# A change to a kernel

A Trainium2 kernel in raw Bass. Each change is traced through the code before it is run; then its result is given, and at the end why.

## The inputs

From the reference program:

~~~python
D_MODEL = 1024
BATCH = 1
SEQ = 256
DEPTH = 1
GRID_W = 64
CTX_LEN = 256
N_MOD = 6
NORM_EPS = 1e-6
MIX_WIDTH = D_MODEL
RET_HEADS = 4
RET_WIDTH = MIX_WIDTH // 2
RET_DV = RET_WIDTH // RET_HEADS
RET_DK = RET_DV // 2
RET_CHUNK = 128
DIFF_HEADS = 4
DIFF_WIDTH = MIX_WIDTH - RET_WIDTH
DIFF_DV = DIFF_WIDTH // DIFF_HEADS
DIFF_D = DIFF_DV // 2
Q_BLOCK = 128
ROPE_DIM = RET_DK
ROPE_BASE = 10000.0
RET_QK_COLS = RET_HEADS * RET_DK
IN_SPLITS = (RET_QK_COLS, 2 * RET_QK_COLS, 2 * RET_QK_COLS + RET_WIDTH, 2 * RET_QK_COLS + 2 * RET_WIDTH, 2 * RET_QK_COLS + 2 * RET_WIDTH + DIFF_WIDTH, 2 * RET_QK_COLS + 2 * RET_WIDTH + 2 * DIFF_WIDTH)
IN_COLS = 2 * RET_QK_COLS + 2 * RET_WIDTH + 3 * DIFF_WIDTH
PEER_HEADS = 8
PEER_NKEYS = 128
PEER_N_EXPERTS = PEER_NKEYS * PEER_NKEYS
PEER_QDIM = 256
PEER_HALF = PEER_QDIM // 2
PEER_TOPK = 16
PEER_BLOCK = 128
D_PLE = 256
D_MIX = 2 * D_MODEL
GM_WIDTH = D_MIX // 2
GM_HEADS = 8
GM_HEAD_DIM = GM_WIDTH // GM_HEADS
def setup_inputs(seed=0):
    out = dict(first_inputs(seed))
    for name, value in second_inputs(seed + 1).items():
        if name != "x":
            out[name + "_2"] = value
    return out
def setup_inputs(seed=0):
    import zlib
    import numpy as np
    out = dict(_drawn_inputs(seed))
    spreads = {}
    factors = {'norm1_g': 8.0,
     'norm2_g': 8.0,
     'ret_norm_g': 8.0,
     'diff_qk_norm_g': 8.0,
     'diff_lambda': 5.666,
     'diff_norm_g': 31.422,
     'peer_w_query': 3.233,
     'peer_sub_keys': 3.243,
     'peer_u': 3.617,
     'peer_v': 3.233,
     'gm_ln_g_2': 91.11,
     'gm_ln_b_2': 200.0,
     'conv_b_2': 29.878,
     'ple_norm_2': 200.0,
     'ple_b_gate_2': 200.0,
     'ffn1_norm_2': 8.0,
     'mix_norm_2': 4.573,
     'gm_b_s_2': 28.2,
     'gm_out_norm_2': 8.0,
     'dt_bias_2': 3.046,
     'a_log_2': 4.511,
     'd_skip_2': 52.971,
     'ssm_norm_2': 8.0,
     'ffn2_norm_2': 8.0,
     'p_2': 2.884,
     'ple_w_gate_2': 4.152,
     'ple_w_proj_2': 2.893}
    for name, (base, spread) in spreads.items():
        noise = np.random.default_rng([zlib.crc32(name.encode()), seed]).standard_normal(out[name].shape)
        drawn = base * np.exp(spread * noise) if base else spread * noise
        out[name] = __import__('jax').numpy.asarray(drawn.astype(out[name].dtype))
    for name, factor in factors.items():
        out[name] = (out[name] * factor).astype(out[name].dtype)
    return out
~~~

## The kernel

This version passes the check below. Parts that the changes do not touch are left out, as marked.

~~~python
from contextlib import ExitStack
import numpy as np
import concourse.bass as bass
from concourse import mybir
F32 = mybir.dt.float32
F32R = mybir.dt.float32r
BF16 = mybir.dt.bfloat16
U32 = mybir.dt.uint32
ALU = mybir.AluOpType
ACT = mybir.ActivationFunctionType
AXX = mybir.AxisListType.X
MUL, ADD, SUB, MAX, MIN, EQ = ALU.mult, ALU.add, ALU.subtract, ALU.max, ALU.min, ALU.is_equal
# ... lines 13 to 17 left out
HF = CH // 2
NH = 4
AHEAD = 3
# ... lines 21 to 29 left out
def offsets(spec):
    at, out = 0, {}
# ... lines 32 to 36 left out
ROFF, NROW = offsets(ROWS)
# ... lines 38 to 41 left out
    def wait_ge(self, sem, value):
        if self.passed.get(sem.name, 0) < value:
            self.passed[sem.name] = value
            self.e.wait_ge(sem, value)
# ... lines 46 to 48 left out
    def did(self, ins, sem=None):
        sem = self.own if sem is None else sem
        self.given[sem.name] = self.given.get(sem.name, 0) + 1
        self.prev = (sem, self.given[sem.name])
        return ins.then_inc(sem, 1)
def bc(ap, axis, n):
    a = ap.unsqueeze(axis)
# ... lines 56 to 63 stand in the diff
    j = h - (2 * NU - NG)
    return range(16 * j // NG, 16 * (j + 1) // NG) if j >= 0 else range(0)
PEER_U, PEER_V = {}, {}
def peer_order():
    order = [("u", c) for c in range(NU)]
# ... lines 69 to 72 left out
    return order
for _n, (_k, _c) in enumerate(peer_order()):
    (PEER_U if _k == "u" else PEER_V)[_c] = U_PEER + 2 * _n
def ffn_at(base, c):
# ... lines 77 to 168 stand in the diff
    while n < min(split + AHEAD + (u in ORD), len(SPLIT)):
        needed = range(u, 2 * (SPLIT[n] // 2 - NRAW) + 2)
        if any(w < U_OUT1 and HALVES[w][0] == "mod" for w in needed):
# ... lines 172 to 174 left out
REACH = [reach(u) if u <= U_OUT1 else min(ORD[u] + AHEAD + 1, len(SPLIT)) for u in range(U_END)]
def win_tables():
    evac, n = {}, 0
# ... lines 178 to 187 left out
    bank = win_bank(p, i)
    return max([WIN_EVAC[q, j] for q in range(p) for j in tiles_of(GROUPS[q]) if win_bank(q, j) == bank], default=0)
# ... lines 190 to 196 stand in the diff
def turned_at(j, i, k):
    return 16 * j + 8 * i + k + 1
# ... lines 199 to 205 stand in the diff
            return es.enter_context(nc.sbuf_tensor(name, [128, *shape], dt))
        def sem(name):
            return es.enter_context(nc.semaphore(name))
        PB = [es.enter_context(nc.psum_tensor(f"pb{i}", [128, 512], F32)) for i in range(8)]
# ... lines 210 to 212 left out
        HX = sb("HX", 2, 8, 256, dt=F32R)
        HC = sb("HC", 2, 8, 256, dt=F32R)
        cols = sb("cols", NCOL)
        rows = sb("rows", NROW)
        x = sb("x", 2, 1024)
        x_keep = nc.dram_tensor("x_keep", (128, 2048), F32).ap()
        modT = sb("modT", 48, 2)
        sm = sb("sm", 64)
        fsc = sb("fsc", 3, 256)
        AW = 26000
        ar = sb("ar", AW)
        def col(name):
            return cols[:, COFF[name][0]:COFF[name][1]]
# ... lines 226 to 228 left out
        class Arena:
            def __init__(self, at=0):
                self.at = at
            def get(self, *shape, dt=None):
                n = 1
                for s in shape:
                    n *= s
                v = ar[:, self.at:self.at + n]
                self.at += n
                assert self.at <= AW, self.at
                if dt is not None:
                    v = v.bitcast(dt)
                if len(shape) == 2:
                    v = v.rearrange("p (a b) -> p a b", a=shape[0])
                if len(shape) == 3:
# ... lines 244 to 250 stand in the diff
                                              sem("s_keys"))
        s_std = sem("s_std")
        s_tr, s_f, s_fh, s_fl = sem("s_tr"), sem("s_f"), sem("s_fh"), sem("s_fl")
        s_nd, s_nt, s_nf, s_nh, s_nl, s_eps = (sem("s_nd"), sem("s_nt"), sem("s_nf"), sem("s_nh"), sem("s_nl"),
                                               sem("s_eps"))
        s_t0 = sem("s_t0")
# ... lines 257 to 262 stand in the diff
            sem("s_win"), sem("s_wev"), sem("s_sqk"), sem("s_qn"), sem("s_qs"), sem("s_qk"), sem("s_rk"), sem("s_ht"),
# ... lines 264 to 290 left out
        def landed(u):
            n = u // 2
            return s_raw[n % NRAW], 16 * (n // NRAW + 1)
# ... lines 294 to 297 left out
        def used(u):
            return ORD[u] + 1
        def read(u):
# ... lines 301 to 307 stand in the diff
            pair = (w_hi[:, ORD[u] % NH, :], w_lo[:, ORD[u] % NH, :])
            return pair if pat is None else [p.rearrange(pat, **kw) for p in pair]
        a1 = Arena()
        ctx = a1.get(2, 1024)
# ... lines 312 to 314 left out
        msk = a1.get(4, 1024)
        kTd = a1.get(4, 512)
        PT = a1.get(2, 1024)
        yv = a1.get(2, 1024)
        dist = a1.get(4, 512)
# ... lines 320 to 327 left out
        crow_ctx, scr, junk = msk[:, 0, :], msk[:, 1, :], msk[:, 2, :]
# ... lines 329 to 336 left out
        rs = sm[:, 58:62]
        epsc = sm[:, 56:57]
        part, root_ = sb_[:, 0:2], sb_[:, 2:4]
# ... lines 340 to 346 stand in the diff
        s1, s2 = yv[:, 0, 0:512], yv[:, 1, 0:512]
        r8 = sa[:, 0:8]
        sqk = [PT[:, 0, 0:512], PT[:, 0, 512:1024]]
        dg4 = PT[:, 1, 0:512].rearrange("p (i t) -> p i t", i=4)
# ... lines 351 to 367 left out
        S = a5.get(16, 128)
# ... lines 369 to 471 left out
        def hl(k, i):
            return [HX[:, s_, k, i * 128:(i + 1) * 128] for s_ in range(2)]
        def cl(k, i):
            return [cat[k // 8][:, s_, k % 8, i * 128:(i + 1) * 128] for s_ in range(2)]
# ... lines 476 to 486 stand in the diff
            k = n - TB_U
            H_ = cat[k // 8]
            return H_[:, 0, k % 8, :], H_[:, 1, k % 8, :], col("catg")[:, k:k + 1], None
# ... lines 490 to 501 left out
        def bank_of(n):
            for first, banks in ((TB_Y, (4, 5, 6, 7)), (TB_U, (4, 5, 6, 7)), (TB_RET, (4, 5)),
                                 (TB_DIFF, (6, 7))):
                if n >= first:
# ... lines 506 to 523 stand in the diff
                    e.dma_start(skeep, keys_d).then_inc(s_keys, 16)
                if n == U_QUERY // 2 + 4:
                    e.wait_ge(s_res, result(N_PEER, 1, 1))
                    e.dma_start(x_keep, x[:, :, :].rearrange("p i d -> p (i d)")).then_inc(s_xkeep, 16)
# ... lines 528 to 533 stand in the diff
                e.dma_start(raw[:, n % NRAW, :], wall[n]).then_inc(s_raw[n % NRAW], 16)
            for i in range(2):
                for hf in range(2):
                    s_ = slice(hf * 512, (hf + 1) * 512)
                    e.wait_ge(s_fin, 2 * i + hf + 1)
                    e.dma_start(out_d[i * 128:(i + 1) * 128, s_], gt[:, i, s_]).then_inc(s_out, 16)
            e.wait_ge(s_out, 64)
        def tensor_program(e):
            t = Engine(e, s_used)
            def mm(o, l, r, start, stop):
                return e.matmul(o, l, r, start=start, stop=stop, skip_group_check=True)
# ... lines 545 to 548 left out
            def block(n, src, nt=2):
                b, old = bank_of(n)
                if old is not None:
                    t.wait_ge(s_fl, old + 1)
                for i in range(nt):
                    ins = e.transpose(PB[b][:, i * 128:(i + 1) * 128], src(i), ident)
                t.did(ins, s_tr)
            def mod_block(n):
                u = HALF_OF["mod", n]
# ... lines 558 to 583 stand in the diff
                    i0 = (i % 2) * 128
                    for kk in range(2):
                        k = 2 * hh + kk
                        ins = mm3(o, [src[:, s_, k, i0:i0 + 128] for s_ in range(2)], [v_[:, kk, c0:512] for v_ in wv],
# ... lines 588 to 592 left out
            def head_turn(bank, srcs):
                for j, s_ in enumerate(srcs):
                    ins = e.transpose(PB[bank][:, j * 128:(j + 1) * 128], s_, ident)
                t.did(ins, s_ht)
            for name, n, *more in FRONT:
# ... lines 598 to 616 stand in the diff
# ... lines 617 to 725 left out
            def row_of(first, ones, dg, banks):
                for k in range(8):
                    yield
                    t.wait_ge(s_dg, first + k + 1)
                    t.did(mm(PB[banks[k // 4]][:, (k % 4) * 128:(k % 4 + 1) * 128], ones, dg[:, k % 2, :], True, True),
                          s_row)
            def row1():
                t.wait_ge(s_ones, 1)
                t.wait_ge(s_fl, TB_RET)
# ... lines 735 to 970 left out
            def y_blocks():
                t.wait_ge(s_yn, 4)
                t.wait_ge(s_fl, TB_Y)
# ... lines 974 to 989 left out
        def scalar_program(e):
            a = Engine(e, s_a)
            made = 0
            def act(out, in_, func, scale=1.0, bias=None, acc=None, sig=None, free=False):
                if not free:
                    a.settle()
                kw = {} if bias is None else {"bias": bias}
# ... lines 997 to 1005 stand in the diff
                        a.wait_ge(s_used, made - NH + 1)
                    act(w_hi[:, made % NH, :], raw_half(w), ACT.Copy, sig=s_hi)
                    made += 1
            def high(n):
                hi, _, gain, shift = block_of(n)
                if shift is None:
# ... lines 1012 to 1018 stand in the diff
                act(t1, t1, ACT.Exp, scale=-1.0, sig=s_spa)
                a.wait_ge(s_sp, 2 * n + 2)
                act(t3, t2, ACT.Ln, sig=s_spa)
            def halves_squared(j, i, scr_):
                for hf in range(2):
                    a.wait_ge(s_res, result(j, i, hf))
                    act(scr_, x[:, i, hf * 512:(hf + 1) * 512], ACT.Square, scale=1.0 / 32,
                        acc=rs[:, 2 * i + hf:2 * i + hf + 1])
# ... lines 1027 to 1032 left out
            def highs(j, i, ks=range(8)):
                for k in ks:
                    if j == N_PEER:
                        if k % 2:
# ... lines 1037 to 1039 left out
                            act(scaled4[:, k % 4, :], norm_bank(j, i, k), ACT.Identity, scale=G2[:, k:k + 1],
                                bias=modT[:, 24 + k, 0:1])
# ... lines 1042 to 1065 left out
            a.wait_ge(s_cols, 16)
            act(c2, c2, ACT.Silu, sig=s_c2)
# ... lines 1068 to 1078 stand in the diff
                if name == "gammas":
# ... lines 1080 to 1092 stand in the diff
                    for i in tiles_of(g):
# ... lines 1094 to 1098 left out
                        src = PB[2][:, 256 * (i == 2):256 + 256 * (i == 2)] if narrow else PB[i][:, :]
# ... lines 1100 to 1119 left out
                elif name == "score":
# ... lines 1121 to 1123 left out
                    for p in range(2):
                        m_ = mx[:, 2 * r + p:2 * r + p + 1]
                        a.wait_ge(s_mx, 2 * n + p + 1)
                        act(E[r][p], PB[4 + p][:, :], ACT.Exp, scale=qpos[:, i, 2 * h + p:2 * h + p + 1], bias=m_,
                            acc=sums[:, 2 * r + p:2 * r + p + 1], sig=s_ex)
# ... lines 1129 to 1136 left out
                elif name == "mask":
                    lf, lb = lg[:, n:n + 1], lg[:, 4 + n:5 + n]
                    a.wait_ge(s_dist, 16)
                    a.wait_ge(s_mk, 2 * n + 1)
                    act(msk[:, n, 0:512], mtmp[0], ACT.Exp)
                    act(msk[:, n, 512:1024], dist[:, 2, :], ACT.Exp, scale=lf)
                    if n:
                        a.wait_ge(s_mk, 2 * n)
# ... lines 1145 to 1170 left out
            for c in range(8):
                for m in range(2):
                    ahead(U_QUERY + 2 * c + m)
                a.wait_ge(s_used, used(U_QUERY + 2 * c + 1))
# ... lines 1175 to 1227 left out
            def ffn(base, n0):
                def gate_up(c):
# ... lines 1230 to 1232 left out
                    a.wait_ge(s_used, used(at[0] + 1))
# ... lines 1234 to 1303 left out
            for gi, (dst, f) in enumerate([(m_v, ACT.Gelu), (m_v, ACT.Gelu), (m_u, ACT.Gelu), (m_u, ACT.Gelu),
# ... lines 1305 to 1310 left out
                a.wait_ge(s_used, used(U_IN2 + 4 * gi + 3))
# ... lines 1312 to 1351 left out
        def vector_program(e):
            v = Engine(e, s_v)
            made = 0
            def tt(out, a_, b_, op, sig=None, free=False):
                if not free:
                    v.settle()
                v.did(e.tensor_tensor(out, a_, b_, op), sig)
            def ts(out, a_, c0, c1=None, op0=MUL, op1=None, sig=None):
                v.settle()
                if op1 is None:
                    v.did(e.tensor_scalar(out, a_, c0, None, op0), sig)
                else:
                    v.did(e.tensor_scalar(out, a_, c0, c1, op0, op1), sig)
            def stt(out, a_, s_, b_, op0=MUL, op1=ADD, sig=None, free=False):
                if not free:
                    v.settle()
                v.did(e.scalar_tensor_tensor(out, a_, s_, b_, op0, op1), sig)
# ... lines 1369 to 1374 left out
            def rcp(out, a_, sig=None):
                v.settle()
                v.did(e.reciprocal(out, a_), sig)
            def ahead(u):
                nonlocal made
                while made < REACH[u]:
                    w = SPLIT[made]
                    if w not in LO_POOL:
                        v.wait_ge(s_hi, made + 1)
                        tt(w_lo[:, made % NH, :], raw_half(w), w_hi[:, made % NH, :].bitcast(F32), SUB, sig=s_lov)
                    made += 1
# ... lines 1386 to 1392 stand in the diff
                hi, lo, gain, shift = block_of(n)
                if shift is None:
                    stt(lo, block_bank(n), gain, hi.bitcast(F32), MUL, SUB, sig=s_fl, free=True)
                else:
                    tt(lo, fsc[:, n % 3, :], hi.bitcast(F32), SUB, sig=s_fl, free=True)
            def blocks(first, n):
                for k in range(n):
                    scaled(first + k)
                    if k:
                        low(first + k - 1)
                    yield
                low(first + n - 1)
            def turn(first, n):
                for _ in blocks(first, n):
                    pass
            def softplus(n, out, a_, t1, t2, t3, sign):
# ... lines 1409 to 1416 left out
                tt(t2, t2, out, ADD)
                rcp(t2, t2)
                tt(t3, t3, t2, MUL)
                tt(t3, t3, t1, MUL)
# ... lines 1421 to 1427 stand in the diff
                def difference(k):
# ... lines 1429 to 1444 left out
            def norm(j, last, add):
# ... lines 1446 to 1457 left out
                else:
# ... lines 1459 to 1461 left out
                    norm_lows(j, 0, range(4, 8))
# ... lines 1463 to 1480 stand in the diff
                red(r_, heads8(sqk[n % 2]))
                ts(r_, r_, 1.0 / 64, EPS, MUL, ADD, sig=s_qn)
                g_ = qkg[:, 0:64] if n < 2 else qkg[:, 64:128]
                tt(heads8(ap), heads8(ap), bc(g_, 1, 8), MUL)
# ... lines 1485 to 1491 left out
            def rope(ap, i, sig):
# ... lines 1493 to 1512 left out
            def maxima(n):
                i, h, r = n // 4, n % 4, n % 2
                for p in range(2):
# ... lines 1516 to 1518 left out
                    ts(m_, m_, qneg[:, i, 2 * h + p:2 * h + p + 1], sig=s_mx)
            def mean_squares(ysq, i, c0, at):
                y_ = yv[:, i, c0:c0 + 512]
# ... lines 1522 to 1537 stand in the diff
                    softplus(0, lg, row("logit"), sa[:, 0:8], sb_[:, 0:8], sc[:, 0:8], -1)
                    ts(lg, lg, -1.0, sig=s_lg)
# ... lines 1540 to 1544 left out
                    tt(lam, sa[:, 0:1], sa[:, 1:2], SUB)
# ... lines 1546 to 1563 stand in the diff
                    v.wait_ge(s_wev, group_done(3 if n < 2 else 4))
                    unit(n, pj(n, 1536, 2048) if n < 2 else pj(n - 2, 2048, 2560))
                elif name == "rope":
                    if n < 2:
                        rope(pj(n, 1536, 2048), n, s_qk)
                    elif n < 4:
                        rope(pj(n - 2, 2048, 2560), n - 2, s_qk)
                    else:
# ... lines 1572 to 1578 stand in the diff
                    maxima(n)
                elif name == "turn" and n == 7:
                    combine(7)
                elif name == "mask":
                    lf, lb = lg[:, n:n + 1], lg[:, 4 + n:5 + n]
                    v.wait_ge(s_dist, 16)
                    ts(mtmp[0], dist[:, 1, :], lb)
                    stt(mtmp[0], dist[:, 0, :], lf, mtmp[0], sig=s_mk)
                    v.wait_ge(s_mka, n + 1)
# ... lines 1588 to 1621 left out
            def row_of(first, colap, dst, dg, banks):
                for k in range(8):
                    if k >= 2 or first:
                        v.wait_ge(s_row, first + max(k - 1, 0))
                    ts(dg[:, k % 2, :], ident, colap(k), sig=s_dg)
                    yield
                v.wait_ge(s_row, first + 8)
# ... lines 1629 to 1638 left out
            steps = row_of(0, lambda k: modT[:, 16 + k, 0:1], gate, dg1, [6, 7])
            for k in range(1, 4):
# ... lines 1641 to 1650 stand in the diff
                    c_ = slice(8 * half_, 8 * half_ + 8)
                    v.settle()
                    for vals, idx, src in jobs:
# ... lines 1654 to 1786 left out
            def ffn(base, n0):
                def gate_up(c):
# ... lines 1789 to 1793 left out
                    v.wait_ge(s_used, used(at[1] + 1))
# ... lines 1795 to 1817 left out
            for c in range(6):
                for m in range(2):
                    ahead(U_XBC + 2 * c + m)
                v.wait_ge(s_used, used(U_XBC + 2 * c + 1))
# ... lines 1822 to 1948 left out
            for i in range(2):
                for g_ in range(2):
                    s_ = slice(g_ * 512, (g_ + 1) * 512)
# ... lines 1952 to 1958 left out
            def added(i):
# ... lines 1960 to 1968 left out
            def gates(i):
                for hf in range(2):
                    s_ = slice(hf * 512, (hf + 1) * 512)
                    tt(gt[:, i, s_], PB[GT_BANK[2 * i + hf]][:, :], big2[:, s_], ADD, sig=s_gt, free=True)
            def gated_rows(i):
                for hf in range(2):
                    s_ = slice(hf * 512, (hf + 1) * 512)
                    v.wait_ge(s_sg2, 2 * i + hf + 1)
# ... lines 1977 to 1983 stand in the diff
                    stt(gt[:, i, s_], x[:, i, s_], root_[:, i:i + 1], big2[:, 1024 + hf * 512:1536 + hf * 512], MUL, MUL,
                        sig=s_fin)
            v.wait_ge(s_t0, N_END + 1)
            gates(0)
            gated_rows(0)
            v.wait_ge(s_used, used(U_PLEG + 7))
# ... lines 1990 to 1993 left out
        def gpsimd_program(e):
            p = Engine(e, s_p)
            made = 0
            def ahead(u):
                nonlocal made
                while made < REACH[u]:
                    w = SPLIT[made]
                    if w in LO_POOL:
                        if w in (U_PEER + 7, U_PEER + 20):
                            p.wait_ge(*LOW[w - 1])
                        p.wait_ge(s_hi, made + 1)
                        p.settle()
                        p.did(e.tensor_tensor(w_lo[:, made % NH, :], raw_half(w),
                                              w_hi[:, made % NH, :].bitcast(F32), SUB), s_lop)
                    made += 1
# ... lines 2009 to 2016 left out
            e.dma_start(big[:, 0:2048], bigrows_d[0:2048].partition_broadcast(128)).then_inc(s_big, 16)
            e.dma_start(gw, gws_d.rearrange("p (h t) -> p h t", h=8)).then_inc(s_gw, 16)
# ... lines 2019 to 2025 left out
            e.dma_start(big2, bigrows_d[2048:4096].partition_broadcast(128)).then_inc(s_big, 16)
            e.dma_start(pT, pT_d.rearrange("p (k t) -> p k t", k=2)).then_inc(s_pt, 16)
# ... lines 2028 to 2043 left out
def kernel(**inputs):
# ... lines 2045 to 2058 left out
    wr = a["w_mod"][0].T.reshape(48, 128, HF)
# ... lines 2060 to 2075 left out
    wall = np.concatenate(chunks)
# ... lines 2077 to 2079 left out
    quarter = 16
# ... lines 2081 to 2107 left out
    dist = np.stack([np.maximum(d, 0), np.maximum(-d, 0), d + 256, 256 - d]).astype(f)
    dist = dist.reshape(4, 2, 128, 256).transpose(2, 0, 1, 3).reshape(128, 2048)
    pT = a["p_2"][0, 0].T.reshape(2, 128, 256).transpose(1, 0, 2).reshape(128, 512)
# ... lines 2111 to 2117 stand in the diff
    aps = [nc.dram_tensor(f"in_{k}", v.shape, F32, kind="ExternalInput").ap() for k, v in arrays.items()]
    out = nc.dram_tensor("out", (256, 1024), F32, kind="ExternalOutput").ap()
    program(nc, *aps, out, wall.shape[0])
    res = run(nc, [{f"in_{k}": v for k, v in arrays.items()}], core_ids=[0])
    return res.results[0]["out"].reshape(1, 256, 1024)
~~~

## The check

Each version is built for the chip and then run in the instruction-level simulator with its race detector on. The run must end, and the outputs must be finite and agree with the reference within bounds. A version can fail by a data race, a semaphore race, a deadlock, NaN or inf, wrong values, a read of memory that it has not written, or a refusal by the build. The simulator fills memory that was never written with NaN and refuses most reads of bytes that still belong to an earlier tile.

## Change 1, to the kernel above

~~~diff
--- before.py
+++ after.py
@@ -56,8 +56,8 @@
     shape = list(a.shape)
     shape[axis] = n
     return a.broadcast_to(shape)
-U_FRONT, U_OUT1, U_QUERY, U_PEER = 0, 72, 80, 96
-U_FFN1, U_XBC, U_IN2, U_OUT2, U_FFN2, U_PLEP, U_PLEG, U_END = 352, 418, 430, 454, 470, 536, 538, 546
+U_FRONT, U_OUT1, U_QUERY, U_PEER = 0, 40, 48, 64
+U_FFN1, U_XBC, U_IN2, U_OUT2, U_FFN2, U_PLEP, U_PLEG, U_END = 320, 386, 398, 422, 438, 504, 506, 514
 NU = 26
 NG = 22
 def blocks_after(h):
@@ -77,92 +77,108 @@
     gate = base if c == 0 else base + 4 + 6 * (c - 1)
     down = base + 8 + 6 * c if c < 10 else base + 64
     return gate, gate + 2, down
-LO_POOL = (set(range(84, 96 + 5)) | set(range(96 + 7, 96 + 12))
-           | set(range(96 + 20, 96 + 25))
-           | set(range(421, 457)))
+LO_POOL = (set(range(U_QUERY, U_PEER + 5)) | set(range(U_PEER + 7, U_PEER + 12))
+           | set(range(U_PEER + 20, U_PEER + 25))
+           | set(range(U_XBC + 3, U_OUT2 + 3)))
 GROUPS = [3, 4, 5, 0, 1, 2]
 def tiles_of(g):
     return [0, 1] if g in (2, 3) else [0, 1, 2, 3]
-MOD_PE = range(6)
-EARLY = [6, 0, 7, 1, 8, 9, 2, 10, 3, 11, 12, 4, 13, 5, 14, 15]
+MOD_PE = [8, 9, 10, 11, 12, 14]
+NMOD = 16
 def front_steps():
     steps = []
-    def mods(a, b):
-        steps.extend(("mod", n) for n in range(a, b))
+    def mods(*ns):
+        steps.extend(("mod", n) for n in ns)
     def win(p, h, *more):
         steps.append(("win", p, h))
         steps.extend(more)
-    for n in EARLY[:8]:
-        mods(n, n + 1)
-    steps.append(("diag", 0))
-    for n in EARLY[8:]:
-        mods(n, n + 1)
-    steps.extend([("xturn", 0), ("gain", 0)])
-    win(0, 0, ("cturn", 0))
-    win(0, 1, ("cturn", 1), ("cturn", 2), ("ctx", 0), ("ctx", 1))
-    win(0, 2, ("cturn", 3), ("ctx", 2), ("ctx", 3))
-    win(0, 3, ("evac", 0), ("ctx", 4), ("ctx", 5))
-    win(1, 0, ("ctx", 6), ("ctx", 7), ("square", 0))
-    mods(16, 18)
-    win(1, 1, ("square", 1), ("unit", 0))
-    mods(18, 19)
-    win(1, 2, ("rope", 0), ("unit", 1), ("gammas", 0))
-    mods(19, 20)
-    win(1, 3, ("evac", 1), ("rope", 1))
-    mods(20, 22)
+    mods(0, 8, 1, 9)
+    steps.extend([("diag", 0), ("xturn", 0)])
+    mods(2)
+    steps.extend([("diag", 1), ("cturn", 0), ("gain", 0), ("rows", 0)])
+    mods(10, 3, 11)
+    steps.extend([("xturn", 1), ("cturn", 1), ("gain", 1), ("rows", 1)])
+    win(0, 0)
+    mods(4, 12, 5, 13)
+    steps.extend([("xturn", 2), ("cturn", 2), ("gain", 2), ("rows", 2)])
+    win(0, 1)
+    mods(6, 14, 7, 15)
+    steps.extend([("xturn", 3), ("cturn", 3), ("gain", 3), ("rows", 3)])
+    win(0, 2)
+    win(0, 3, ("evac", 0))
+    mods(16, 17)
+    win(1, 0, ("square", 0), ("square", 1), ("unit", 0))
+    mods(18)
+    win(1, 1, ("rope", 0), ("unit", 1))
+    mods(19)
+    win(1, 2, ("rope", 1))
+    mods(20, 21)
+    win(1, 3, ("evac", 1), ("gammas", 0))
     win(2, 0, ("square", 2), ("square", 3), ("unit", 2), ("qturn", 0), ("qturn", 1))
-    mods(22, 23)
+    mods(22)
     win(2, 1, ("rope", 2), ("unit", 3), ("qturn", 2), ("qturn", 3))
-    mods(23, 24)
+    mods(23)
     win(2, 2, ("rope", 3), ("square", 4), ("unit", 4))
+    mods(24)
     win(2, 3, ("evac", 2), ("square", 5), ("unit", 5))
+    mods(25)
     win(3, 0, ("kturn", 0), ("kturn", 1))
-    mods(24, 26)
+    mods(26, 27)
     win(3, 1, ("kturn", 2), ("kturn", 3), ("score", 0))
-    mods(26, 27)
+    mods(28)
     win(3, 2, ("score", 1), ("turn", 0))
-    mods(27, 28)
+    mods(29)
     steps.extend([("score", 2), ("weigh", 0), ("turn", 1)])
     win(3, 3, ("evac", 3), ("score", 3), ("weigh", 1), ("turn", 2))
-    mods(28, 30)
+    mods(30, 31)
     steps.extend([("score", 4), ("weigh", 2), ("turn", 3)])
-    win(4, 0, ("score", 5), ("weigh", 3), ("turn", 4), ("mask", 0))
-    mods(30, 31)
+    win(4, 0, ("score", 5), ("weigh", 3), ("turn", 4))
+    mods(32, 33)
     win(4, 1, ("score", 6), ("weigh", 4), ("turn", 5), ("rope", 4))
-    mods(31, 32)
+    mods(34, 35)
     win(4, 2, ("score", 7), ("weigh", 5), ("turn", 6), ("rope", 5))
-    mods(32, 33)
-    win(4, 3, ("evac", 4), ("weigh", 6), ("turn", 7), ("mask", 1))
-    mods(33, 34)
-    win(5, 0, ("rturn", 0), ("weigh", 7), ("mask", 2))
-    win(5, 1, ("rturn", 1), ("mask", 3))
-    mods(34, 36)
-    win(5, 2, ("rscore", 0), ("dnorm", 0))
-    mods(36, 38)
+    mods(36, 37)
+    win(4, 3, ("evac", 4), ("weigh", 6), ("turn", 7))
+    mods(38, 39)
+    win(5, 0, ("rturn", 0), ("weigh", 7), ("mask", 0), ("mask", 1))
+    win(5, 1, ("rturn", 1), ("mask", 2))
+    win(5, 2, ("rscore", 0), ("mask", 3), ("dnorm", 0))
     win(5, 3, ("evac", 5), ("rscore", 1), ("rweigh", 0))
-    mods(38, 40)
-    steps.extend([("added", 1), ("rscore", 2), ("rweigh", 1)])
-    mods(40, 42)
-    steps.extend([("rscore", 3), ("rweigh", 2)])
-    mods(42, 43)
-    steps.extend([("rweigh", 3), ("dblocks", 0)])
-    mods(43, 48)
-    steps.extend([("rnorm", 0), ("added", 2)])
+    steps.extend([("rscore", 2), ("rweigh", 1), ("added", 1)])
+    steps.extend([("rscore", 3), ("rweigh", 2), ("rweigh", 3), ("dblocks", 0), ("rnorm", 0)])
     return steps
 FRONT = front_steps()
-def front_halves():
-    order = [s for s in FRONT if s[0] in ("mod", "win")]
-    first = [s for s in order if s[:2] == ("win", 0)]
-    rest = [s for s in order if s not in first]
-    at = rest.index(("mod", EARLY[12]))
-    return rest[:at] + first + rest[at:]
-HALVES = front_halves()
+HALVES = [s for s in FRONT if s[0] == "win" or (s[0] == "mod" and s[1] < NMOD)]
 assert len(HALVES) == U_OUT1
 HALF_OF = {s: u for u, s in enumerate(HALVES)}
 SPLIT = [u for u in range(U_END) if u >= U_OUT1 or HALVES[u][0] == "win"]
 ORD = {u: n for n, u in enumerate(SPLIT)}
-LO_POOL |= {HALF_OF["win", p, h] for p in (0, 3, 4, 5) for h in range(4)} | set(range(U_QUERY, U_QUERY + 4))
-MOD_V = [s[1] for s in HALVES if s[0] == "mod" and s[1] not in MOD_PE]
+LO_POOL |= {HALF_OF["win", p, h] for p in (0, 3, 4, 5) for h in range(4)}
+GATE2 = range(40, 48)
+MOD_V = [s[1] for s in FRONT if s[0] == "mod" and s[1] not in MOD_PE] + list(GATE2)
+def mod_slot(n):
+    return (n % 4, (n - NMOD) // 4) if n < GATE2[0] else (4 + n % 2, (n - GATE2[0]) // 2)
+def mod_issue():
+    at, u = {}, 0
+    for s in FRONT:
+        if s in HALF_OF:
+            u = HALF_OF[s]
+        elif s[0] == "mod" or s[0] == "mask":
+            at[s] = u
+    for n in GATE2:
+        at["mod", n] = U_OUT1 + (n - GATE2[0]) // 2
+    out, chunk = {}, 0
+    for n in range(NMOD, 48):
+        if n < NMOD + 4:
+            before = HALF_OF["win", 0, 2]
+        elif n in GATE2[:2]:
+            before = at["mask", 3]
+        else:
+            before = at["mod", n - (2 if n in GATE2 else 4)]
+        chunk = max(chunk, (before + 9) // 2)
+        out.setdefault(chunk, []).append(n)
+    return out
+MOD_ISSUE = mod_issue()
 def reach(u):
     split = sum(1 for w in SPLIT if w < u)
     n = split
@@ -190,7 +206,7 @@
 def group_done(g):
     p = GROUPS.index(g)
     return max(WIN_EVAC[p, i] for i in tiles_of(g))
-TB_X, TB_CTX, TB_DIFF, TB_RET, TB_U, TB_Y = 0, 8, 16, 20, 24, 32
+TB_DIFF, TB_RET, TB_U, TB_Y = 16, 20, 24, 32
 N_PEER, N_F1, N_MIX, N_F2, N_PLE, N_END = range(6)
 def result(j, i, half):
     return 4 * j + 2 * i + half + 1
@@ -199,7 +215,7 @@
 def bank_turned(j, i, k):
     return turned_at(j, i, k if i else 7 if j == N_PEER else k // 4 * 4 + 3)
 CTX_AT = {0: -256, 1: 256 - 512, 4: 768 - 2048, 5: 1280 - 2560}
-def program(nc, wall, keys_d, cols_d, rows_d, bigrows_d, crow_d, dist_d, x_d, ctx_d, pT_d, gws_d, out_d, n_chunks):
+def program(nc, wall, keys_d, cols_d, rows_d, bigrows_d, crow_d, wmod_d, dist_d, x_d, ctx_d, pT_d, gws_d, out_d, n_chunks):
     assert n_chunks * 2 == U_END
     with ExitStack() as es:
         def sb(name, *shape, dt=F32):
@@ -244,7 +260,7 @@
                     v = v.rearrange("p (a b c) -> p a b c", a=shape[0], b=shape[1])
                 return v
         s_v, s_a, s_p = sem("s_v"), sem("s_a"), sem("s_p")
-        s_rows, s_cols, s_x, s_dist = sem("s_rows"), sem("s_cols"), sem("s_x"), sem("s_dist")
+        s_rows, s_cols, s_x, s_ctx, s_dist = sem("s_rows"), sem("s_cols"), sem("s_x"), sem("s_ctx"), sem("s_dist")
         s_big, s_gw, s_pt, s_out = sem("s_big"), sem("s_gw"), sem("s_pt"), sem("s_out")
         s_raw = [sem(f"s_raw{i}") for i in range(NRAW)]
         s_hi, s_lov, s_lop, s_used, s_keys = (sem("s_hi"), sem("s_lov"), sem("s_lop"), sem("s_used"),
@@ -257,6 +273,7 @@
         s_xkeep, s_xback = sem("s_xkeep"), sem("s_xback")
         s_res = sem("s_res")
         s_sp, s_spa, s_lg, s_lam, s_lama = sem("s_sp"), sem("s_spa"), sem("s_lg"), sem("s_lam"), sem("s_lama")
+        s_rawm = [sem(f"s_rawm{i}") for i in range(6)]
         s_crow, s_c2, s_modu, s_modv, s_mod = sem("s_crow"), sem("s_c2"), sem("s_modu"), sem("s_modv"), sem("s_mod")
         s_mk, s_mka = sem("s_mk"), sem("s_mka")
         s_win, s_wev, s_sqk, s_qn, s_qs, s_qk, s_rk, s_ht, s_heads = (
@@ -301,7 +318,9 @@
             if u in ORD:
                 return LOW[u]
             n = HALVES[u][1]
-            return (s_modu, MOD_PE.index(n) + 1) if n in MOD_PE else (s_modv, MOD_V.index(n) + 1)
+            return (s_modu, MOD_PE.index(n) + 1) if n in MOD_PE else summed(n)
+        def summed(n):
+            return s_modv, MOD_V.index(n) + 1
         def raw_half(u):
             return raw[:, (u // 2) % NRAW, (u % 2) * HF:(u % 2 + 1) * HF]
         def parts(u, pat=None, **kw):
@@ -340,7 +359,8 @@
         dgn = fsc[:, 2, :].rearrange("p (i t) -> p i t", i=2)
         c2 = col("c2")
         c2v = c2.rearrange("p (k j) -> p k j", j=2)
-        pm = PB[3][:, 0:96].rearrange("p (n j) -> p n j", j=2)
+        pm = [PB[6 + b][:, 0:12].rearrange("p (n j) -> p n j", j=2) for b in range(2)]
+        mod_raw = [msk[:, h, :] for h in range(4)] + [dist[:, 2 * h:2 * h + 2, :].rearrange("p a b -> p (a b)") for h in range(2)]
         G1 = sc[:, 0:16].rearrange("p (k j) -> p k j", j=2)
         G2 = sa[:, 0:8]
         qkg = row("qkg")
@@ -476,11 +496,10 @@
         def y_block(i, k):
             return yv[:, i, k * 128:(k + 1) * 128]
         def block_of(n):
-            if n < TB_CTX:
-                return HX[:, 0, n, :], HX[:, 1, n, :], G1[:, n, 0:1], modT[:, n, 0:1]
             if n < TB_DIFF:
-                k = n - TB_CTX
-                return HC[:, 0, k, :], HC[:, 1, k, :], G1[:, k, 1:2], modT[:, k, 1:2]
+                k, j = n // 4 * 2 + n % 2, n % 4 // 2
+                H_ = HC if j else HX
+                return H_[:, 0, k, :], H_[:, 1, k, :], G1[:, k, j:j + 1], modT[:, k, j:j + 1]
             if n < TB_U:
                 k = n - TB_RET if n >= TB_RET else 4 + n - TB_DIFF
                 return HC[:, 0, k, :], HC[:, 1, k, :], mg[:, k:k + 1], None
@@ -506,18 +525,20 @@
                     return banks[(n - first) % len(banks)], n - len(banks) if n - first >= len(banks) else None
         def block_bank(n):
             if n < TB_DIFF:
-                return PB[4 + n % 8 // 2][:, n % 2 * 256:n % 2 * 256 + 256]
+                return PB[4 + n % 4 // 2][:, n % 2 * 256:n % 2 * 256 + 256]
             return PB[bank_of(n)[0]][:, 0:256]
         def sync_program(e):
             e.dma_start(cols[:, :], cols_d).then_inc(s_cols, 16)
             e.dma_start(crow_ctx, crow_d[1024:2048].partition_broadcast(128)).then_inc(s_crow, 16)
             e.dma_start(crow, crow_d[0:1024].partition_broadcast(128)).then_inc(s_crow, 16)
             for n in range(n_chunks):
+                if n == 1:
+                    e.dma_start(x[:, :, :], x_d.rearrange("(i p) d -> p i d", p=128)).then_inc(s_x, 16)
                 if n == 2:
+                    e.dma_start(ctx, ctx_d.rearrange("(i p) d -> p i d", p=128)).then_inc(s_ctx, 16)
+                if n == 6:
                     e.dma_start(rows[:, :], rows_d.partition_broadcast(128)).then_inc(s_rows, 16)
-                    e.dma_start(x[:, :, :], x_d.rearrange("(i p) d -> p i d", p=128)).then_inc(s_x, 16)
-                    e.dma_start(ctx, ctx_d.rearrange("(i p) d -> p i d", p=128)).then_inc(s_x, 16)
-                if n == 14:
+                if n == 10:
                     e.dma_start(dist, dist_d.rearrange("p (a b) -> p a b", a=4)).then_inc(s_dist, 16)
                 if n == U_QUERY // 2:
                     e.wait_ge(s_pt_, 8)
@@ -528,6 +549,17 @@
                 if n == PEER_V[44] // 2:
                     e.wait_ge(s_w, 24)
                     e.dma_start(x[:, :, :].rearrange("p i d -> p (i d)"), x_keep).then_inc(s_xback, 16)
+                for m in MOD_ISSUE.get(n, []):
+                    place, times = mod_slot(m)
+                    if m < NMOD + 4:
+                        e.wait_ge(*summed(15))
+                        e.wait_ge(s_std, 2)
+                    elif m in GATE2[:2]:
+                        e.wait_ge(s_mk, 8)
+                        e.wait_ge(s_mka, 4)
+                    else:
+                        e.wait_ge(*summed(m - (2 if m in GATE2 else 4)))
+                    e.dma_start(mod_raw[place], wmod_d[m - NMOD]).then_inc(s_rawm[place], 16)
                 if n >= NRAW:
                     for u in (2 * (n - NRAW), 2 * (n - NRAW) + 1):
                         e.wait_ge(*read(u))
@@ -558,26 +590,28 @@
                 w = raw_half(u).rearrange("p (k n) -> p k n", k=8)
                 t.wait_ge(*landed(u))
                 t.wait_ge(s_c2, 1)
+                quarter, q = n % 8 // 2, MOD_PE.index(n)
+                if quarter >= 2:
+                    t.wait_ge(s_mod, quarter - 1)
                 for k in range(8):
-                    ins = mm(pm[:, n, :], w[:, k, :], c2v[:, k, :], k == 0, k == 7)
+                    ins = mm(pm[quarter % 2][:, q, :], w[:, k, :], c2v[:, k, :], k == 0, k == 7)
                 t.did(ins, s_modu)
-            def first_turn(n, src, dg):
-                for i in range(2):
-                    ins = mm(block_bank(n)[:, i * 128:(i + 1) * 128], src[:, i, n % 8 * 128:(n % 8 + 1) * 128],
-                             dg4[:, dg + i, :], True, True)
-                t.did(ins, s_tr)
+            def first_turn(h, src, j):
+                for k in (2 * h, 2 * h + 1):
+                    for i in range(2):
+                        ins = mm(block_bank(4 * h + 2 * j + k % 2)[:, i * 128:(i + 1) * 128], src[:, i, k * 128:(k + 1) * 128],
+                                 dg4[:, 2 * j + i, :], True, True)
+                    t.did(ins, s_tr)
             def projection(p, hh):
                 g, u = GROUPS[p], HALF_OF["win", p, hh]
                 wv = parts(u, "p (k n) -> p k n", k=2)
                 t.wait_ge(*LOW[u])
-                t.wait_ge(s_fl, TB_X + 2 * hh + 2)
+                t.wait_ge(s_fl, 4 * hh + 2)
                 for i in tiles_of(g):
                     if hh == 0 and win_free(p, i):
                         t.wait_ge(s_wev, win_free(p, i))
-                    if hh == 0 and i == 3 and p == 0:
-                        t.wait_ge(s_mod, 1)
                     if i >= 2:
-                        t.wait_ge(s_fl, TB_CTX + 2 * hh + 2)
+                        t.wait_ge(s_fl, 4 * hh + 4)
                     c0 = 256 if (g == 0 and i >= 2) else 0
                     o = PB[win_bank(p, i)][:, 256 * (i == 2):256 + 256 * (i == 2)] if c0 else PB[i][:, :]
                     src = HX if i < 2 else HC
@@ -598,19 +632,21 @@
                 if name == "mod" and n in MOD_PE:
                     mod_block(n)
                 elif name == "xturn":
-                    t.wait_ge(s_x, 32)
+                    t.wait_ge(s_x, 16)
                     t.wait_ge(s_nd, 2)
-                    for k in range(8):
-                        first_turn(TB_X + k, x, 0)
+                    if n:
+                        t.wait_ge(s_f, 2 * n)
+                    first_turn(n, x, 0)
                 elif name == "cturn":
+                    t.wait_ge(s_ctx, 16)
                     t.wait_ge(s_nd, 4)
-                    t.wait_ge(s_f, 2 * n + 2)
-                    for k in (2 * n, 2 * n + 1):
-                        first_turn(TB_CTX + k, ctx, 2)
+                    if n:
+                        t.wait_ge(s_fh, 4 * n)
+                    first_turn(n, ctx, 1)
                 elif name == "win":
                     projection(n, more[0])
                 elif name == "qturn":
-                    t.wait_ge(s_f, 16)
+                    t.wait_ge(s_fl, 16)
                     t.wait_ge(s_qk, 2)
                     if n >= 2:
                         t.wait_ge(s_heads, n - 1)
@@ -997,9 +1033,9 @@
                 if acc is not None:
                     kw["accum_out"] = acc
                 a.did(e.activation(out, in_, func, scale=scale, **kw), sig)
-            def ahead(u):
+            def ahead(u, only=False):
                 nonlocal made
-                while made < REACH[u]:
+                while made < (ORD[u] + 1 if only else REACH[u]):
                     w = SPLIT[made]
                     a.wait_ge(*landed(w))
                     if made >= NH:
@@ -1012,7 +1048,13 @@
                     a.wait_ge(s_tr, n + 1)
                     act(hi, block_bank(n), ACT.Copy, scale=gain, sig=s_fh)
                 else:
-                    a.wait_ge(s_f, n + 1)
+                    if n % 4 < 2:
+                        a.wait_ge(s_f, n // 4 * 2 + n % 4 + 1)
+                    else:
+                        a.wait_ge(s_tr, n // 4 * 4 + 4)
+                        if n >= 3:
+                            a.wait_ge(s_fl, n - 2)
+                        act(fsc[:, n % 3, :], block_bank(n), ACT.Identity, scale=gain, bias=shift)
                     act(hi, fsc[:, n % 3, :], ACT.Copy, sig=s_fh)
             def softplus_parts(n, t1, t2, t3):
                 a.wait_ge(s_sp, 2 * n + 1)
@@ -1068,11 +1110,12 @@
             a.wait_ge(s_crow, 32)
             for r in (crow_ctx, crow):
                 act(r, r, ACT.Silu, sig=s_c2)
-            a.wait_ge(s_x, 32)
-            for i, s in enumerate([x[:, 0, :], x[:, 1, :], ctx[:, 0, :], ctx[:, 1, :]]):
-                act(scr, s, ACT.Square, scale=1.0 / 32, acc=rs[:, i:i + 1])
             a.wait_ge(s_eps, 1)
-            act(rs, rs, ACT.Sqrt, bias=epsc, sig=s_std)
+            for j, (src, here) in enumerate(((x, s_x), (ctx, s_ctx))):
+                a.wait_ge(here, 16)
+                for i in range(2):
+                    act(scr, src[:, i, :], ACT.Square, scale=1.0 / 32, acc=rs[:, 2 * j + i:2 * j + i + 1])
+                act(rs[:, 2 * j:2 * j + 2], rs[:, 2 * j:2 * j + 2], ACT.Sqrt, bias=epsc, sig=s_std)
             def qk_rows(n):
                 return pj(n, 1536, 2048) if n < 2 else pj(n - 2, 2048, 2560)
             for name, n, *more in FRONT:
@@ -1080,13 +1123,12 @@
                     softplus_parts(0, sa[:, 0:8], sb_[:, 0:8], sc[:, 0:8])
                     a.wait_ge(s_lam, 1)
                     act(sa[:, 0:2], sa[:, 0:2], ACT.Exp, sig=s_lama)
-                elif name == "gain":
-                    ahead(HALF_OF["win", 0, 0])
-                    for k in range(8):
-                        high(TB_X + k)
-                elif name == "ctx":
-                    high(TB_CTX + n)
-                elif name == "win" or (name == "mod" and n >= 16):
+                elif name == "rows":
+                    for b in range(4 * n, 4 * n + 4):
+                        high(b)
+                        if b % 4 == 1:
+                            ahead(HALF_OF["win", 0, n], only=True)
+                elif name == "win":
                     ahead(HALF_OF[(name, n, *more)])
                 elif name == "evac":
                     g, u = GROUPS[n], HALF_OF["win", n, 3]
@@ -1386,7 +1428,7 @@
             def scaled(n):
                 _, _, gain, shift = block_of(n)
                 if shift is not None:
-                    v.wait_ge(s_tr, n // 2 * 2 + 2)
+                    v.wait_ge(s_tr, n // 4 * 4 + 2)
                     ts(fsc[:, n % 3, :], block_bank(n), gain, shift, MUL, ADD, sig=s_f)
             def low(n):
                 v.wait_ge(s_fh, n + 1)
@@ -1421,7 +1463,7 @@
                 ts(t1, a_, float(sign), 0.0, MUL, MAX)
                 tt(out, t1, t3, ADD)
             def inverse(j, i):
-                v.wait_ge(s_std, 1 + 2 * j + i + 1)
+                v.wait_ge(s_std, 2 + 2 * j + i + 1)
                 rcp(root_[:, i:i + 1], root_[:, i:i + 1])
                 ts(dgn[:, i, :], ident, root_[:, i:i + 1], sig=s_nd)
             def norm_lows(j, i, ks):
@@ -1463,18 +1505,31 @@
                     inverse(j, 1)
                 norm_lows(j, 1, range(8))
             def mod_block(n):
-                u = HALF_OF["mod", n]
-                w = raw_half(u)
-                v.wait_ge(*landed(u))
-                if n < 16:
+                if n >= NMOD:
+                    place, times = mod_slot(n)
+                    w = mod_raw[place]
+                    v.wait_ge(s_rawm[place], 16 * times + 16)
+                else:
+                    u = HALF_OF["mod", n]
+                    w = raw_half(u)
+                    v.wait_ge(*landed(u))
                     v.wait_ge(s_c2, 2)
                     v.did(e.scalar_tensor_tensor(junk, w, 1.0, crow_ctx, MUL, MUL, accum_out=modT[:, n, 1:2]))
                     v.wait_ge(s_c2, 3)
                 v.settle()
                 v.did(e.scalar_tensor_tensor(w, w, 1.0, crow, MUL, MUL, accum_out=modT[:, n, 0:1]), s_modv)
-            def added_mods(a_, b, n):
-                bias = col("bmod")[:, a_:b]
-                tt(modT[:, a_:b, 0:n], modT[:, a_:b, 0:n], bc(bias, 2, n), ADD)
+            def added_mods(a_, b):
+                tt(modT[:, a_:b, 0], modT[:, a_:b, 0], col("bmod")[:, a_:b], ADD)
+            def gains(h):
+                quarter = (2 * h, 2 * h + 1, 2 * h + 8, 2 * h + 9)
+                v.wait_ge(s_modu, max(MOD_PE.index(n) for n in quarter if n in MOD_PE) + 1)
+                for n in quarter:
+                    src = modT[:, n, :]
+                    if n in MOD_PE:
+                        src = pm[h % 2][:, MOD_PE.index(n), :]
+                    ts(modT[:, n, :], src, col("bmod")[:, n:n + 1], op0=ADD, sig=s_mod if n == 2 * h + 9 else None)
+                s_ = slice(2 * h, 2 * h + 2)
+                stt(G1[:, s_, :], modT[:, 2 * h + 8:2 * h + 10, :], 1.0, bc(col("n1")[:, s_], 2, 2), ADD, MUL)
             def unit(n, ap):
                 r_ = r8s[:, n, :]
                 v.wait_ge(s_sqk, n + 1)
@@ -1522,16 +1577,13 @@
                 tt(ysq[:, i, :], y_, y_, MUL)
                 red(r16[:, at:at + 4], heads4(ysq[:, i, :]))
             v.wait_ge(s_cols, 16)
-            ctx_blocks = blocks(TB_CTX, 8)
             for name, n, *more in FRONT:
                 if name == "mod" and n not in MOD_PE:
-                    if n >= 16:
-                        ahead(HALF_OF[name, n])
                     mod_block(n)
                 elif name == "diag":
-                    v.wait_ge(s_std, 1)
-                    rcp(rs, rs)
-                    for i in range(4):
+                    v.wait_ge(s_std, n + 1)
+                    rcp(rs[:, 2 * n:2 * n + 2], rs[:, 2 * n:2 * n + 2])
+                    for i in (2 * n, 2 * n + 1):
                         ts(dg4[:, i, :], ident, rs[:, i:i + 1], sig=s_nd)
                 elif name == "gammas":
                     v.wait_ge(s_rows, 16)
@@ -1546,18 +1598,12 @@
                     ts(lam, lam, LAM_INIT, op0=ADD)
                     ts(mg[:, 4:8], mg[:, 4:8], 1.0 - LAM_INIT)
                 elif name == "gain":
-                    ahead(HALF_OF["win", 0, 0])
-                    added_mods(len(MOD_PE), 16, 2)
-                    v.wait_ge(s_modu, len(MOD_PE))
-                    tt(modT[:, 0:6, :], pm[:, 0:6, :], bc(col("bmod")[:, 0:6], 2, 2), ADD, sig=s_mod)
-                    for j in range(2):
-                        ts(G1[:, :, j], modT[:, 8:16, j], 1.0, op0=ADD)
-                        tt(G1[:, :, j], G1[:, :, j], col("n1"), MUL)
-                    turn(TB_X, 8)
-                elif name == "ctx":
-                    next(ctx_blocks)
-                    if n == 7:
-                        next(ctx_blocks, None)
+                    gains(n)
+                elif name == "rows":
+                    scaled(4 * n)
+                    scaled(4 * n + 1)
+                    for b in range(4 * n, 4 * n + 4):
+                        low(b)
                 elif name == "win":
                     ahead(HALF_OF[(name, n, *more)])
                 elif name == "unit":
@@ -1572,7 +1618,7 @@
                         v.wait_ge(s_wev, group_done(0))
                         rope(pj(n - 4, 0, 512), n - 4, s_rk)
                 elif name == "added":
-                    added_mods(*((16, 40) if n == 1 else (40, 48)), 1)
+                    added_mods(NMOD, GATE2[0])
                 elif name == "score":
                     if n:
                         combine(n - 1)
@@ -1641,10 +1687,15 @@
                 ahead(U_OUT1 + k)
                 for _ in range(2):
                     next(steps, None)
+                mod_block(GATE2[2 * k - 2])
+                mod_block(GATE2[2 * k - 1])
             turn(TB_RET, 4)
             ahead(U_OUT1 + 4)
             for _ in steps:
                 pass
+            mod_block(GATE2[6])
+            mod_block(GATE2[7])
+            added_mods(GATE2[0], 48)
             norm(N_PEER, U_OUT1 + 7, lambda i: gated(i, gate, yo1))
             def top16(jobs):
                 for half_ in range(2):
@@ -1977,7 +2028,7 @@
                     tt(gt[:, i, s_], gt[:, i, s_], prs[:, s_] if i else PB[4 + hf][:, :], MUL, free=True)
                     tt(x[:, i, s_], x[:, i, s_], gt[:, i, s_], ADD, sig=s_res)
             def scaled_rows(i):
-                v.wait_ge(s_std, 1 + 2 * N_END + i + 1)
+                v.wait_ge(s_std, 2 + 2 * N_END + i + 1)
                 rcp(root_[:, i:i + 1], root_[:, i:i + 1])
                 for hf in range(2):
                     s_ = slice(hf * 512, (hf + 1) * 512)
@@ -2111,7 +2162,7 @@
     gws = a["gm_w_s_2"][0].transpose(2, 0, 1).reshape(128, 1024)
     keys = a["peer_sub_keys"][0].transpose(3, 0, 1, 2).reshape(128, CH)
     arrays = {"wall": wall, "keys": keys, "cols": cols_h, "rows": rows_h, "bigrows": big_h, "crow": np.concatenate([a["c"][0], a["c_ctx"]]),
-              "dist": dist,
+              "wmod": wr[NMOD:], "dist": dist,
               "x": a["x"][0], "ctx": a["ctx"][0], "pT": pT, "gws": gws}
     arrays = {k: np.ascontiguousarray(v) for k, v in arrays.items()}
     nc = bacc.Bacc("TRN2", target_bir_lowering=False, num_devices=1)
~~~

### Trace

1. Hunks in order.
- `U_*`: the front shrinks from 72 to 40 halves and later bases fall by 32.
- `LO_POOL` becomes symbolic. `MOD_PE = [8,9,10,11,12,14]`. `FRONT` is reordered into four quarters. New are `GATE2`, `mod_slot` and `MOD_ISSUE`.
- `TB_X` and `TB_CTX` go; `wmod_d`, `s_ctx` and six `s_rawm` arrive; `summed` is added.
- `pm` moves to PB6/PB7; `mod_raw` lies on `msk` and `dist`.
- `block_of`, `block_bank`: blocks 4h, 4h+1 are x in PB4, and 4h+2, 4h+3 are ctx in PB5.
- Sync: loads move, and mod DMAs 16..47 are added.
- Tensor: new waits on `s_mod`, `s_f`, `s_fh`, `s_fl`.
- Scalar: `ahead(only)`, ctx scaling through `fsc`, two `s_std` increments, step `rows`.
- Vector: `s_std` offsets, `gains`, `added_mods`, `GATE2` blocks after the front.
- Host: `wr[NMOD:]`.

2. Counts. 24 `win` plus 16 `mod` give 40 = `U_OUT1`. The halves are mods 0,8,1,9,2,10,3,11 (0..7), win00 (8), mods 4,12,5,13 (9..12), win01 (13), mods 6,14,7,15 (14..17), win02 (18), win03 (19), then 20..39. The old ranges 80..100 and 421..456 equal `U_QUERY..U_PEER+4` and `U_XBC+3..U_OUT2+2` under the old bases. The host lines that build `wall` are left out.

3. Can TensorE and VectorE meet in PB6 or PB7? The Trainium skill, page "PSUM — Partial Sum Buffer", says two engines on one bank and quadrant collide whatever the columns.
- Mods 8, 9 go to PB6; 10, 11 to PB7; 12 to PB6; 14 to PB7.
- `gains(h)` waits for `s_modu` 2, 4, 5, 6, which is the last matmul of its quarter.
- Mod 12 waits for `s_mod` 1, raised by the read of mod 9. Mod 14 waits for `s_mod` 2, raised by the read of mod 11.
- `start` at k == 0 of mod 9 clears written-bits only, after group 8 has finished, so the data of mod 8 stays.
- `qturn` waits for `s_fl` 16, and `low(15)` follows `gains(3)`.

4. PB4 and PB5. `xturn h` raises `s_tr` to 4h+2 and `cturn h` to 4h+4. `scaled` waits for `n // 4 * 4 + 2`, and the ctx branch of `high` waits for `n // 4 * 4 + 4`, so each bank is complete before it is read. `xturn n` waits for `s_f` 2n, both reads of the previous quarter. `cturn n` waits for `s_fh` 4n, the Copy of block 4n-1, which settles behind the Identity that read PB5. `s_tr`, `s_fh` and `s_fl` still end the quarters at 16. `s_f` ends at 8, and the printed wait for 16 has moved to `s_fl`.

5. Is an `fsc` slot overwritten early?
- Quarter 0 uses slots 0,1,2,0. Block 3 waits for `s_fl` 1, that is `low(0)`.
- Block 4 (slot 1) and block 5 (slot 2) are written by VectorE after `low(1)` and `low(2)`, which waited on `s_fh`.
- Block 6 waits for `s_fl` 4 (`low(3)`, slot 0). Block 15 waits for 13 (`low(12)`, slot 0).
- ScalarE reads `G1` and `modT` in block 4h+2 only after the `s_f` wait of block 4h, and `scaled(4h)` settles behind `gains(h)`.
- `gammas` reuses `sc[:, 0:8]` after `low(15)` has seen `s_fh` 16.

6. The new operands. An Identity activation from PSUM with pointer scale and bias has one PSUM input on ScalarE. `ts(modT[:, n, :], pm...)` has one PSUM tensor and an SBUF pointer scalar. The `stt` into `G1` pairs [128,2,2] with a [128,2,2] broadcast. All start at partition 0.

7. Mod DMAs into `msk`. Slots 0..2 hold `crow_ctx`, `scr` and `junk`. DMAs 16..19 wait for `summed(15)`, whose instruction settles behind the last `junk` write and `crow_ctx` read, and for `s_std` 2, which follows the last `scr` write. Mod 20 (slot 0, times 1) waits for `summed(16)`, and VectorE waits for `s_rawm[0]` 32. Mod 39 is slot 3, times 5, value 96. The Trainium skill, page "DMA: Bandwidth & Descriptors", warns against two DMAs in flight on one semaphore; the `summed` wait leaves one per slot. Masks write `msk[:, n]` after `s_mk` 2n+1, and VectorE raises `s_mk` 1 only after mod 39.

8. Mod DMAs into `dist`. Mods 40 and 41 wait for `s_mk` 8 and `s_mka` 4. VectorE's reads of `dist[:, 0:2]` for mask 3 end at `s_mk` 7. ScalarE's read of `dist[:, 2]` precedes the rest of its mask step; the lines that raise `s_mka` and `s_mk` 8 are left out. Mods 42..47 wait for `summed(m-2)`, and VectorE's last waits are for 64. The definitions of `crow`, `gate`, `dg1`, `skeep` and `mtmp` are left out, so the longer life of `crow` and `dist` cannot be tested against aliases.

9. Can the sync queue block what VectorE needs? The issue chunks are: 16..19 at 13; 20..22 at 14; 38, 39 at 21; 40, 41 at 23; 42, 43 at 24; 44..47 at 25.
- A step at half u reaches at most three `SPLIT` entries beyond u. At half 13 that is half 20, chunk 10, below 13. At half 19 it is chunk 11, below 14.
- Mask 3 sits at half 38 and reaches half 41, chunk 20, below 23.
- `ahead(41)` needs chunk 22, issued before the wait of mod 40. `ahead(43)` and `ahead(44)` need chunk 23, issued before the waits of mods 42 and 44.
- Mod 46 waits for `summed(44)`, whose DMA stands just ahead of it.
No wait stands before a chunk that its own producer needs.

10. The early `ahead(only=True)`. `NRAW` is left out; the trace takes 4. Half 8 (chunk 4) needs halves 0, 1 read. Half 13 (chunk 6) needs mods 2, 10. Half 18 (chunk 9) needs mods 12, 5. Each precedes the `rows` step that asks for it. With 3, the needs are mods 1, 9; mods 3, 11; mod 13 and win01's low half, also earlier. At win01 ScalarE makes half 20 after `s_used` 1, and `projection(0, 0)` needs only `s_fl` 2 and `LOW[8]`.

11. `s_std` now starts with two increments; `inverse` and `scaled_rows` add 2, and `diag n` waits for n+1. `rcp` on `rs[:, 0:2]` and ScalarE's accumulator on `rs[:, 2:4]` touch different bytes. `s_nd` reaches 2 and then 4, matching the waits of `xturn` and `cturn`. `added_mods(16, 40)` follows mod 39 and precedes `row_of`; `added_mods(40, 48)` follows mod 47.

12. Is `qkg` read before `rows` lands? `unit(0)` precedes `gammas`, which holds the only printed `s_rows` wait. That order is the old one, and the load only moves from chunk 2 to chunk 6, still ahead of chunk 9, which group 3 needs. ScalarE's `square` lines, where a wait could stand, are left out. The printed change removes no wait here.

13. No printed line leads to a fault. The riskiest new access is the DMA of mods 40 and 41 over `dist`, closed by `e.wait_ge(s_mk, 8)` and `e.wait_ge(s_mka, 4)`. Next are the DMAs over `msk`, closed by `summed(15)` and `s_std` 2. The remaining doubt lies in unseen aliases of `crow` and `dist` and in the ordering of `rows`, which would show as a data race or wrong values. The version should pass.

Verdict before the run: it passes the check (chance of passing: 72 in 100).

### Result

The version passed the check. It also gave the right result on a Trainium2 chip.

## Why change 1 passed

A near version failed with a data race:

~~~text
PsumBankConflict: PSUM bank conflict (core 0): DVE READ(pb6) and the earlier PE WRITE(pb6) both use PSUM bank 6, partitions 0-31, and nothing orders them: the earlier instruction is PE instruction #16 and engine DVE is only synchronized with PE instructions through #8.
Prior Instruction I-929 :  PE Matmult out=[dt.float32@pb6_set+2:[[512, 128], [1, 2]]] in=[dt.float32@cols_set+14:[[1100, 128], [1, 2]], dt.float32@raw_set+3968:[[6144, 128], [1, 128]]] start_tensor_calc=False stop_tensor_calc=True tile_size=(128, 128) tile_position=(0, 0)  update:S[s_modu]++1
[cut]
~~~

From that version to this one:

~~~diff
--- before.py
+++ after.py
@@ -1522,8 +1522,9 @@
                 tt(modT[:, a_:b, 0], modT[:, a_:b, 0], col("bmod")[:, a_:b], ADD)
             def gains(h):
-                for n in (2 * h, 2 * h + 1, 2 * h + 8, 2 * h + 9):
+                quarter = (2 * h, 2 * h + 1, 2 * h + 8, 2 * h + 9)
+                v.wait_ge(s_modu, max(MOD_PE.index(n) for n in quarter if n in MOD_PE) + 1)
+                for n in quarter:
                     src = modT[:, n, :]
                     if n in MOD_PE:
-                        v.wait_ge(s_modu, MOD_PE.index(n) + 1)
                         src = pm[h % 2][:, MOD_PE.index(n), :]
                     ts(modT[:, n, :], src, col("bmod")[:, n:n + 1], op0=ADD, sig=s_mod if n == 2 * h + 9 else None)
~~~

The tightest place is `gains(0)`. `pm[0]` lies in PB6, and TensorE writes mod 8 to columns 0:2 and mod 9 to columns 2:4 of that bank, eight matmuls each.

The deciding rule is in the Trainium skill, page "PSUM — Partial Sum Buffer": a TensorE write and a VectorE read on one bank and quadrant collide even on disjoint columns. The message agrees.

The near version waited per mod, `v.wait_ge(s_modu, MOD_PE.index(n) + 1)`, so the read of mod 8 needed only `s_modu` 1. That is "synchronized with PE instructions through #8". I-929, PE instruction #16, writes `pb6_set+2` and raises `s_modu`: it is the last matmul of mod 9. The message does not name the VectorE instruction; it is likely the `ts` on mod 8.

This version waits once for the largest index of the quarter, `max(MOD_PE.index(n) for n in quarter if n in MOD_PE) + 1`, which gives 2, 4, 5, 6, so every write of the quarter into the bank has ended before the first read. The other direction is closed by `t.wait_ge(s_mod, quarter - 1)`: mod 12 re-enters PB6 after the read of mod 9, and mod 14 re-enters PB7 after the read of mod 11. The near version on a chip: not run.

The trace in hindsight. The forecast was right. Step 3 decided it, with the waits 2, 4, 5, 6, though step 13 ranked the mod DMAs as riskier.

Step 10 guessed: "the trace takes 4". The message's `raw_set` row of 6144 is three chunks of 2048, and 3968 = 2048 + 1024 + 896 fits half 3, so `NRAW` is 3; the step's second list applies. "At win01 ScalarE makes half 20" is then likely false: chunk 10 needs halves 14 and 15 read, both mods, which the test in `reach` matches; its body is left out.

Steps 8 and 12 rested on left-out lines. The pass showed no race or wrong value from aliases of `crow` and `dist` or from `rows`.

To carry over. When several matmul groups write different columns of one PSUM bank and another engine reads them, check that the first read waits for the last group that can be in flight in that bank, and that the next group into the bank waits for the last read.
